# A change to a kernel

A Trainium2 kernel in Tile. Each change is traced through the code before it is run; then its result is given, and at the end why.

## The inputs

From the reference program:

~~~python
D_MODEL = 1024
BATCH = 1
SEQ = 512
DEPTH = 2
CTX_LEN = 256
GRID_W = 64
HEAD_DIM = 64
FOURIER_W = 256
FOURIER_GROUPS = 4
ATTN_HEADS = 6
ATTN_KV_HEADS = 2
ATTN_GROUP = ATTN_HEADS // ATTN_KV_HEADS
ATTN_W = ATTN_HEADS * HEAD_DIM
KV_W = ATTN_KV_HEADS * HEAD_DIM
RWKV_HEADS = 6
RWKV_W = RWKV_HEADS * HEAD_DIM
MIX_W = FOURIER_W + ATTN_W + RWKV_W
WINDOW = 128
BLOCK = 128
ROPE_BASE = 10000.0
DECAY_LORA = 64
ICLR_LORA = 64
GATE_LORA = 128
CONV_W = 3
FFN_DIM = 2752
N_MOD = 9
NORM_EPS = 1e-6
GN_EPS = 64e-5
IN_WIDTHS = (FOURIER_W, ATTN_W, KV_W, KV_W, RWKV_W, RWKV_W, RWKV_W, DECAY_LORA, DECAY_LORA, ICLR_LORA, ICLR_LORA, GATE_LORA)
IN_W = FOURIER_W + ATTN_W + 2 * KV_W + 3 * RWKV_W + 2 * DECAY_LORA + 2 * ICLR_LORA + GATE_LORA
kernel_name = 'hybrid_fourier_swa_rwkv7_prefix_dit'
_drawn_inputs = setup_inputs
def setup_inputs(seed: int = 0) -> dict:
    key = jax.random.key(seed)
    ks = jax.random.split(key, 32)
    L, D, F = DEPTH, D_MODEL, FFN_DIM
    f32 = jnp.float32
    def nrm(i, shape, scale):
        return jax.random.normal(ks[i], shape, f32) * scale
    return {
        'x': nrm(0, (BATCH, SEQ, D), 1.0),
        'c': nrm(1, (BATCH, D), 1.0),
        'ctx': nrm(2, (BATCH, CTX_LEN, D), 1.0),
        'c_ctx': nrm(3, (D,), 1.0),
        'mod_w': nrm(4, (L, D, N_MOD * D), 0.5 * D ** -0.5),
        'mod_b': nrm(5, (L, N_MOD * D), 0.02),
        'norm_g': 1.0 + nrm(6, (L, 6, D), 0.05),
        'ffn1_wi': nrm(7, (L, D, 2 * F), D ** -0.5),
        'ffn1_wo': nrm(8, (L, F, D), F ** -0.5),
        'mix_w_in': nrm(9, (L, D, IN_W), D ** -0.5),
        'mix_w_out': nrm(10, (L, MIX_W, D), MIX_W ** -0.5),
        'attn_sink': nrm(11, (L, ATTN_HEADS), 0.5),
        'rwkv_conv': nrm(12, (L, CONV_W, 3 * RWKV_W), 0.2).at[:, CONV_W // 2].add(1.0),
        'rwkv_w0': jax.random.uniform(ks[13], (L, 2, RWKV_W), f32, -6.0, 1.0),
        'rwkv_w2': nrm(14, (L, 2, DECAY_LORA, RWKV_W), 0.1),
        'rwkv_a0': nrm(15, (L, 2, RWKV_W), 0.5),
        'rwkv_a2': nrm(16, (L, 2, ICLR_LORA, RWKV_W), 0.5 * ICLR_LORA ** -0.5),
        'rwkv_g2': nrm(17, (L, GATE_LORA, RWKV_W), GATE_LORA ** -0.5),
        'rwkv_k_k': 0.85 + nrm(18, (L, RWKV_W), 0.05),
        'rwkv_k_a': 1.0 + nrm(19, (L, RWKV_W), 0.05),
        'rwkv_r_k': nrm(20, (L, RWKV_HEADS, HEAD_DIM), 0.1),
        'rwkv_ln_g': 1.0 + nrm(21, (L, RWKV_W), 0.05),
        'rwkv_ln_b': nrm(22, (L, RWKV_W), 0.02),
        'ffn2_wi': nrm(23, (L, D, 2 * F), D ** -0.5),
        'ffn2_wo': nrm(24, (L, F, D), F ** -0.5),
    }
def setup_inputs(seed=0):
    import zlib
    import numpy as np
    out = dict(_drawn_inputs(seed))
    spreads = {}
    factors = {'attn_sink': 64.0,
     'rwkv_w2': 4.426,
     'rwkv_k_k': 15.117,
     'rwkv_k_a': 3.852,
     'rwkv_ln_g': 13.609,
     'rwkv_ln_b': 33.991}
    for name, (base, spread) in spreads.items():
        noise = np.random.default_rng([zlib.crc32(name.encode()), seed]).standard_normal(out[name].shape)
        drawn = base * np.exp(spread * noise) if base else spread * noise
        out[name] = jnp.asarray(drawn.astype(out[name].dtype))
    for name, factor in factors.items():
        out[name] = (out[name] * factor).astype(out[name].dtype)
    return out
~~~

## The kernel

This version passes the check below. Parts that the changes do not touch are left out, as marked.

~~~python
from contextlib import ExitStack
import numpy as np
import concourse.bass as bass
import concourse.tile as tile
from concourse import mybir
F32 = mybir.dt.float32
F32R = mybir.dt.float32r
BF = mybir.dt.bfloat16
AF = mybir.ActivationFunctionType
OP = mybir.AluOpType
AX = mybir.AxisListType
PS = bass.MemoryType.PSUM
DR = bass.MemoryType.DRAM
D, S, CL, DEPTH, FFN = 1024, 512, 256, 2, 2752
NT = S + CL
# ... lines 16 to 18 left out
def r32(ap):
    return ap.bitcast(F32)
TOTAL = {True: 190.0, False: 190.0}
class Net:
# ... lines 23 to 30 left out
        self.dma = nc.sync.dma_start
        cp = self.cp
        self.ident = self.const("ident", [128, 128])
# ... lines 34 to 48 left out
    def pool(self, name, bufs=1, **k):
# ... lines 50 to 66 left out
        ps = self.pst.tile([128, 512], F32, name="pm", tag="m")
# ... lines 68 to 71 left out
    def cond(self):
# ... lines 73 to 76 left out
        sl = self.xp.tile([16, 128], F32, name="crow2", tag="prow", bufs=2)
        nc.scalar.activation(sl, rows, AF.Silu)
        ps = self.pst.tile([128, 512], F32, name="pm", tag="m")
# ... lines 80 to 98 left out
    def mod_steps(self, l, m, wp, pf):
        nc = self.nc
        self.mod_tiles(l)
        steps = []
        for h in range(2):
            cs = slice(m * D + h * 512, m * D + (h + 1) * 512)
# ... lines 105 to 113 left out
                    self.behind(nc.tensor.matmul(st["ps"][r], lhsT=self.cTz[:, 4 * q + g], rhs=w[:, g], start=(q == 0), stop=(q == 1),
                                     tile_position=(0, 32 * g)))
# ... lines 116 to 131 left out
    def mod(self, l, ms, stg):
        nc = self.nc
        self.mod_tiles(l)
        ps = self.pst.tile([128, 512], F32, name="pmod", tag="m")
# ... lines 136 to 158 left out
        pt = self.pst.tile([128, 4, 128], F32, name="pmT", tag="m")
# ... lines 160 to 173 left out
    def gate_row(self, l, n, m, s, half):
        nc = self.nc
        t = self.xp.tile([128, D], F32, name="grow" + s, tag="grow" + s, bufs=1)
        src = self.md[l][m][(0 if s == "l" else 1), :]
        self.dma(t, bass.AP(tensor=src.tensor, offset=src.offset, ap=[[0, 128], [1, D]]))
        gb = self.rows("gb")
        src = self.a["norm_g"][l, n]
        self.dma(gb, bass.AP(tensor=src.tensor, offset=src.offset, ap=[[0, 128], [1, D]]))
# ... lines 182 to 194 left out
    def new_h(self):
        self.hT = {}
        for s, n in (("l", S), ("c", CL)):
# ... lines 198 to 200 left out
    def prenorm(self, t, x, cols, xn):
# ... lines 202 to 208 left out
        if s == "l":
            self.pairs.append((i - 1) * 128)
        self.late.append([2, lambda: self.spread(s, i, cols[s])])
    def flush(self, rest=True):
        for e in self.late:
            e[0] -= 1
        while self.late and (rest or self.late[0][0] == 0):
            self.late.pop(0)[1]()
    def spread(self, s, i, cols):
# ... lines 218 to 221 left out
        for k2 in range(4):
            ps = self.pst.tile([128, 2, 256], F32, name="ptr", tag="a")
            f = self.xp.tile([128, 2, 256], F32, name="hf", tag="hf", bufs=2)
            for k in range(2):
                kt = 2 * k2 + k
                for j in range(2):
                    nc.tensor.transpose(ps[:, k, j * 128:(j + 1) * 128], pair[j][:, kt * 128:(kt + 1) * 128], self.ident)
# ... lines 229 to 231 left out
            nc.vector.tensor_sub(lo, f, r32(hi))
# ... lines 233 to 253 left out
    def split_w(self, srcs, shape):
# ... lines 255 to 258 left out
        for src in srcs:
            if len(shape) == 2:
                self.dma(t[i:i + src.shape[0]], src)
                i += src.shape[0]
            else:
                self.dma(t[:, :, i:i + src.shape[-1]], src)
                i += src.shape[-1]
        nc.scalar.copy(h, t)
        nc.vector.tensor_sub(o, t, r32(h))
        return h, o
    def prod(self, ps, w, s, c0, n):
        j = 0
        for kt in range(8):
            for wp, hp in ((0, "h"), (0, "o"), (1, "h")):
                self.nc.tensor.matmul(ps[:, :n], lhsT=w[wp][:, kt], rhs=self.hT[s, hp][:, kt, c0:c0 + n],
                                      start=(j == 0), stop=(j == 23))
                j += 1
    def ffn(self, l, wi, wo, toks, post, mods=(), early=None):
# ... lines 277 to 281 left out
        mods = list(mods)
        with self.pool("ffn", bufs=1) as fp:
# ... lines 284 to 287 left out
            for ci, ch in enumerate(chunks):
                g, units = [], []
                for c0, w in ch:
# ... lines 291 to 294 left out
                    units.append((w, ws))
                def gated(sg, cs, w, pg, pu):
                    if w == 64:
                        r = slice(64, 128)
                        nc.scalar.activation(sg[r, cs], pg[0:64], AF.Silu)
                        nc.vector.tensor_mul(sg[r, cs], sg[r, cs], pg[r])
                    else:
                        nc.scalar.activation(sg[:, cs], pg, AF.Silu)
                        nc.vector.tensor_mul(sg[:, cs], sg[:, cs], pu)
                parts = [("c", 0, CL)] if ctxs else []
                parts += [("l", c0, 256) for c0 in self.pairs] if ci == 0 else [("l", 0, S)]
                n = NT if ctxs else S
                sgs = [acc[t][:, :NT] for t in toks[-2:]] if ci == 0 else [None] * len(units)
                lat = {}
                for group in ([units] if ci == 0 else [[u] for u in units]):
                    for s, c0, m in (parts if ci == 0 else parts[::-1]):
                        if (s, c0) == ("l", self.pairs[1]):
                            self.flush()
                        for ui, (w, ws) in enumerate(units):
                            if (w, ws) not in group:
                                continue
                            if sgs[ui] is None:
                                sgs[ui] = fp.tile([128, NT], F32, name="sg", bufs=1)
# ... lines 318 to 321 left out
                            else:
                                if ui not in lat:
                                    lat[ui] = [self.pst.tile([128, 512], F32, name="pg", tag="a") for _ in ws]
                                ps = [p[:, c0:c0 + m] for p in lat[ui]]
                            for p, wx in zip(ps, ws):
                                self.prod(p, wx, s, c0, m)
                            o = S if s == "c" else c0
                            gated(sg, slice(o, o + m), w, ps[0], ps[-1])
                for sg, (w, ws) in zip(sgs, units):
                    gh = fp.tile([128, NT], F32R, name="gh", bufs=5)
                    if w == 64:
                        r = slice(64, 128)
                        nc.scalar.copy(gh[r, :n], sg[r, :n])
                        nc.vector.tensor_sub(sg[r, :n].bitcast(F32R), sg[r, :n], r32(gh[r, :n]))
                        nc.scalar.copy(gh[0:64, :n], sg[r, :n])
                        go = None
                    else:
                        go = fp.tile([128, NT], F32R, name="go", bufs=5)
                        nc.scalar.copy(gh[:, :n], sg[:, :n])
                        nc.vector.tensor_sub(go[:, :n], sg[:, :n], r32(gh[:, :n]))
                    g.append((gh, go))
                ww = [self.split_w([wo[c0:c0 + w, :]] * (128 // w), [128, D]) for c0, w in ch]
                todo = []
                for (gh, go), (wh, wl) in zip(g, ww):
                    if go is None:
                        todo += [(gh, wh, slice(0, 128)), (gh, wl, slice(64, 128))]
                    else:
                        todo += [(x, y, slice(0, 128)) for x, y in ((gh, wh), (go, wh), (gh, wl))]
                if mods:
                    mods.pop(0)(rp)
                for t in toks:
                    t0 = t[1] * 128 + (S if t[0] == "c" else 0)
                    for hf in range(2):
                        cs = slice(hf * 512, hf * 512 + 512)
                        ps = self.pst.tile([128, 512], F32, name="po", tag="b")
                        for n, (x, y, r) in enumerate(todo):
                            nc.tensor.matmul(ps, lhsT=x[r, t0:t0 + 128], rhs=y[r, cs], start=(n == 0), stop=(n == len(todo) - 1))
                        if ci == 0:
                            nc.scalar.copy(acc[t][:, cs], ps)
                        else:
                            nc.vector.tensor_add(acc[t][:, cs], acc[t][:, cs], ps)
# ... lines 363 to 365 left out
            if early:
                sg = fp.tile([128, NT], F32, name="sg", bufs=1)
                early(sg)
                self.flush()
    def early_keys(self, l, raw):
        nc = self.nc
        win = self.a["mix_w_in"][l].rearrange("(k p) c -> p k c", p=128)
        self.kcd = self.dp.tile([128, NT], F32, name=f"kcd{l}")
        for p in range(3):
            w = self.split_w([win[:, :, 1280 + 128 * p:1408 + 128 * p]], [128, 8, 128])
            ps = self.pst.tile([128, 512], F32, name="pc", tag="c")
            self.prod(ps, w, "c", 0, CL)
            nc.scalar.copy(raw[:, p * CL:(p + 1) * CL], ps[:, :CL])
        self.dma(self.kcd, raw)
    def mixer(self, l, need_ctx):
        nc, tc, a = self.nc, self.tc, self.a
        self.l = l
        self.need_ctx = need_ctx
        win = a["mix_w_in"][l].rearrange("(k p) c -> p k c", p=128)
        hT = self.hT
        with self.pool("mixo", bufs=1) as mo:
            self.mo = mo
            self.sink = mo.tile([128, 2, 6], F32, name="sink")
            sk = a["attn_sink"][l]
            self.dma(self.sink[:, 0], bass.AP(tensor=sk.tensor, offset=sk.offset, ap=[[0, 128], [1, 6]]))
            nc.vector.tensor_scalar(self.sink[:, 1], self.sink[:, 0], -1.0, None, op0=OP.mult)
            lng = mo.tile([102, 384], F32, name="lng")
            g2t = mo.tile([128, 384], F32, name="g2t")
            self.dma(g2t, a["rwkv_g2"][l])
            pc = self.pcol[l]
            sel = mo.tile([128, 3, 6], F32, name="sel")
            self.dma(sel, a["sel"])
            self.zgd = self.dp.tile([128, NT], F32, name=f"zgd{l}")
            self.mixd = self.dp.tile([128, 6, NT], F32, name=f"mixd{l}")
            self.part = [[self.dp.tile([128, D], F32, name=f"part{l}_{j}_{i}") for i in range(6)] for j in range(2)]
            pcs = mo.tile([128, 2, 3, 12], F32, name="pcs")
            self.rw = dict(lng=lng, g2t=g2t, pcs=pcs, sel=sel)
            self.bvd = self.dp.tile([128, 3, NT], F32, name=f"bvd{l}")
            self.vtd = self.dp.tile([2, 64, 12, 3, 64], F32, name=f"vtd{l}")
            self.qd = self.dp.tile([128, 3, NT], F32, name=f"qd{l}")
# ... lines 406 to 412 stand in the diff
                self.rp, self.ring = rp, (3, 3)
                kappa = float(np.exp(np.float64(-0.5)))
                self.at = lambda shape, name="at": pi.tile(shape, F32, name=name, tag="at", bufs=5)
                def load(c0):
                    return self.split_w([win[:, :, c:c + w] for c, w in (c0 if isinstance(c0, list) else [(c0, 128)])], [128, 8, 128])
                def proj(c0, ctxs=True, pcx=None):
                    w = load(c0)
                    pl = pi.tile([128, 512], F32, name="pil", tag="pil", bufs=2)
                    for c in (0, 256) if pcx is not None else (0,):
                        self.prod(pl[:, c:], w, "l", c, 256 if pcx is not None else S)
                    if ctxs and pcx is None:
                        pcx = pi.tile([128, 512], F32, name="pic", tag="pic", bufs=1)
                        self.prod(pcx, w, "c", 0, CL)
                    return pl, pcx[:, :CL] if ctxs else None
                self.mark('inp')
                t, kkt, rk = (rp.tile([102, w], F32, name=x, bufs=1) for x, w in (("selT", 384), ("kkt", 384), ("rk", NT)))
# ... lines 429 to 435 left out
                def unit_keys():
                    parts = ((0, 512), (512, 256))
                    ss = [self.at([128, 512]) for _ in parts]
                    for p in range(3):
                        sq = rp.tile([128, NT], F32, name="sqk", tag="t3", bufs=2)
# ... lines 441 to 447 left out
                    for p in range(3):
                        kn = rp.tile([128, NT], F32, name=f"kn{p}", bufs=1)
                        for c0, w in parts:
                            ps = self.at([128, 512])
                            nc.tensor.matmul(ps[:, :w], lhsT=kkt[96:102, p * 128:(p + 1) * 128], rhs=rk[:, c0:c0 + w], start=True, stop=True)
                            nc.vector.tensor_mul(kn[:, c0:c0 + w], ck[p][:, c0:c0 + w], ps[:, :w])
                        kns.append(kn)
                def conv(i, cv, ctxs, pcx=None):
                    pl, pcx = proj(896 + 128 * i, ctxs=ctxs, pcx=pcx)
                    w = [pc[:, 48 + 9 * j + i:49 + 9 * j + i] for j in range(3)]
                    for ps, c in ((pl, cv[:, :S]), (pcx, cv[:, S:])):
# ... lines 459 to 464 left out
                n = NT if need_ctx else S
                ck = []
                kc = rp.tile([128, NT], F32, name="kc", tag="t3", bufs=2)
                self.dma(kc, self.kcd)
                for p in range(3):
                    ck.append(conv(3 + p, rp.tile([128, NT], F32, name=f"ck{p}", bufs=1), True, pcx=kc[:, p * CL:(p + 1) * CL]))
                unit_keys()
                self.fourier(l, proj, need_ctx)
                self.mark('inp')
                qp = inner.enter_context(self.pool("prep", side="right"))
                self.qp = qp
                bones, tri, a2t = (qp.tile([128, w], F32, name=x, bufs=1) for x, w in (("bones", 128), ("tri", 256), ("a2t", 384)))
# ... lines 477 to 480 left out
                oka, hka = (qp.tile([128, 3], F32, name=x, bufs=1) for x in ("oka", "hka"))
                nc.vector.tensor_scalar(oka, pc[:, 84:87], -0.5, 1.0, op0=OP.mult, op1=OP.add)
                nc.vector.tensor_scalar(hka, pc[:, 84:87], 0.5, None, op0=OP.mult)
                ha0 = qp.tile([128, 6], F32, name="ha0", bufs=1)
                nc.vector.tensor_scalar(ha0, pc[:, 75:81], 0.5, None, op0=OP.mult)
                tw, w2t = ([qp.tile([65, w], F32, name=f"{x}{z}", bufs=1) for z in range(2)] for x, w in (("tw", NT), ("w2t", 384)))
# ... lines 487 to 489 left out
                pl, pcx = proj(2048)
                for z in range(2):
                    nc.scalar.activation(tw[z][0:64, :S], pl[z * 64:(z + 1) * 64], AF.Tanh)
                    nc.scalar.activation(tw[z][0:64, S:], pcx[z * 64:(z + 1) * 64], AF.Tanh)
                    nc.gpsimd.memset(tw[z][64:65], 1.0)
                pl, pcx = proj(2176)
                za = qp.tile([128, NT], F32, name="za", bufs=1)
                nc.vector.tensor_copy(za[:, :S], pl)
                nc.vector.tensor_copy(za[:, S:], pcx)
                pl, pcx = proj(2304, ctxs=need_ctx)
                zg = rp.tile([128, NT], F32, name="zg", tag="t3", bufs=2)
                nc.scalar.activation(zg[:, :S], pl, AF.Tanh, scale=0.5)
                if need_ctx:
                    nc.scalar.activation(zg[:, S:], pcx, AF.Tanh, scale=0.5)
                nc.gpsimd.tensor_scalar(zg[:, :n], zg[:, :n], 0.5, 0.5, op0=OP.mult, op1=OP.add)
                self.dma(self.zgd[:, :n], zg[:, :n])
                rs = [conv(p, qp.tile([128, NT], F32, name=f"r{p}", bufs=1), need_ctx) for p in range(3)]
                parts = ((0, 512), (512, 256))
                def operands(z):
                    sg = qp.tile([128, 6, 384], F32, name="sg", bufs=1)
                    for t in range(6):
                        ps = self.at([128, 384])
# ... lines 512 to 514 left out
                    zs = slice(z * 64, z * 64 + 64)
                    inc = slice(1, 65) if z == 0 else slice(0, 64)
                    exc = slice(0, 64) if z == 0 else slice(1, 65)
                    one, tot = (0, 64) if z == 0 else (64, 0)
                    c64 = lambda x: x.rearrange("q (c t) -> q c t", t=64)
                    for p in range(3):
                        ep = qp.tile([128, 12, 65], F32, name="ep", bufs=2)
                        em, av, kd, at = (qp.tile([128, NT], F32, name=x, tag="op", bufs=6) for x in ("em", "av", "kd", "at"))
                        nc.gpsimd.memset(ep[:, :, one:one + 1], 1.0)
                        for c0, w in parts:
                            ps = self.at([128, 512])
# ... lines 526 to 530 left out
                        nc.scalar.copy(pcs[:, z, p], ep[:, :, tot])
                        for c0, w in parts:
                            ps = self.at([128, 512])
                            nc.tensor.matmul(ps[:, :w], lhsT=a2t[zs, p * 128:(p + 1) * 128], rhs=za[zs, c0:c0 + w], start=True, stop=True)
                            nc.scalar.activation(av[:, c0:c0 + w], ps[:, :w], AF.Tanh, bias=ha0[:, 3 * z + p:3 * z + p + 1], scale=0.5)
                        nc.vector.tensor_mul(c64(at), c64(kns[p]), ep[:, :, exc])
                        self.dma(self.opd[z, 0, :, p], at)
# ... lines 538 to 544 left out
                        rt = qp.tile([128, NT], F32, name="rt", tag="op", bufs=6)
# ... lines 546 to 549 left out
                self.qkv(l, proj, need_ctx)
                self.mark('inp')
                for p in range(3):
                    r = rs[p]
                    v = conv(6 + p, qp.tile([128, NT], F32, name="v", bufs=1), True)
                    vk = rp.tile([128, 6, 2, 64], F32, name="vk", tag="t3", bufs=2)
                    for t0, w in ((0, 4), (4, 2)):
                        ps = self.at([128, 4, 128])
                        for t in range(w):
                            nc.tensor.transpose(ps[:, t], v[:, (t0 + t) * 128:(t0 + t + 1) * 128], self.ident)
                        nc.scalar.copy(vk[:, t0:t0 + w].rearrange("q t h f -> q t (h f)"), ps[:, :w])
# ... lines 561 to 565 left out
                    for c0, w in ((0, 512), (512, 256))[:2 if need_ctx else 1]:
                        ps = self.at([128, 512])
# ... lines 568 to 570 left out
            self.rwkv(l, need_ctx)
    def qkv(self, l, proj, need_ctx):
        self.mark('qkv')
        nc, at, rp, qp = self.nc, self.at, self.rp, self.qp
        wm, kf, vt = self.att
        cos = qp.tile([128, S], F32, name="cos", bufs=1)
        sin = qp.tile([128, S], F32, name="sin", bufs=1)
        perm = qp.tile([128, 128], F32, name="perm", bufs=1)
        self.dma(cos, self.a["ropec"])
        self.dma(sin, self.a["ropes"])
        self.dma(perm, self.a["perm"])
        def rope(ps, dst):
            raw = qp.tile([128, S], F32, name="raw", bufs=2)
            nc.scalar.copy(raw, ps)
            p2 = at([128, S])
            nc.tensor.matmul(p2, lhsT=perm, rhs=raw, start=True, stop=True)
            nc.vector.tensor_mul(dst, raw, cos)
# ... lines 588 to 595 stand in the diff
        nc.scalar.copy(vf[:, S:], pcx)
        for t0, n in ((0, 4), (4, 2)):
            p = at([128, 4, 128])
            for t in range(n):
                nc.tensor.transpose(p[:, t], vf[:, (t0 + t) * 128:(t0 + t + 1) * 128], self.ident)
            nc.vector.tensor_copy(vt[:, t0:t0 + n], p[:, :n])
        for i in range(3):
            pl, pcx = proj([(256 + 64 * i, 64), (256 + 64 * (3 + i), 64)], ctxs=need_ctx)
            q = rp.tile([128, NT], F32, name="q", tag="t3", bufs=2)
            rope(pl, q[:, :S])
            if need_ctx:
# ... lines 607 to 637 stand in the diff
                elif b > 0:
                    nc.vector.tensor_add(sl[:, :128], sl[:, :128], wm[:, 0])
                else:
                    nc.vector.tensor_add(sl[:, 128:256], sl[:, 128:256], wm[:, 1])
                nc.vector.tensor_reduce(mx[:, 1:2], sl[:, :nl], axis=AX.X, op=OP.max)
# ... lines 643 to 649 stand in the diff
            nc.scalar.activation(den[:, 1:2], self.sink[:, 0, h:h + 1], AF.Exp, bias=nm)
            dn = den[:, 3:4]
            nc.vector.tensor_add(dn, den[:, 0:1], den[:, 1:2])
            if lat:
# ... lines 654 to 683 stand in the diff
    def fourier(self, l, proj, need_ctx):
        self.mark('fou')
        nc, tc, at = self.nc, self.tc, self.at
        nt = 6 if need_ctx else 4
        with self.pool("fou", side="right") as fp:
            ch = fp.tile([128, 256], F32, name="chan")
            self.dma(ch, self.a["dftc"])
            tl = fp.tile([128, 2, 4, S], F32, name="dftl")
            self.dma(tl, self.a["dftl"])
            if need_ctx:
                tcx = fp.tile([128, 2, 2, CL], F32, name="dftx")
                self.dma(tcx, self.a["dftx"])
            oh, ol = (fp.tile([128, 2, NT], F32R, name=n) for n in ("oh", "ol"))
            for g in range(2):
                f = fp.tile([128, NT], F32, name="f", bufs=2)
                pl, pcx = proj(128 * g, ctxs=need_ctx)
                nc.scalar.copy(f[:, :S], pl)
                if need_ctx:
                    nc.scalar.copy(f[:, S:], pcx)
                zz = fp.tile([128, nt, 256], F32, name="zz")
                for t in range(0, nt, 2):
                    p = at([128, 2, 256])
                    for j in range(2):
                        nc.tensor.matmul(p[:, j], lhsT=f[:, (t + j) * 128:(t + j + 1) * 128], rhs=ch, start=True, stop=True)
                    nc.scalar.copy(zz[:, t:t + 2], p)
                for s, t0, n, tab in (("l", 0, 4, tl), ("c", 4, 2, None)):
                    if s == "c":
                        if not need_ctx:
# ... lines 712 to 714 left out
                    p = at([128, 512])
                    k = 0
                    for t in range(n):
                        for cs in range(2):
                            nc.tensor.matmul(p[:, :w], lhsT=zz[:, t0 + t, cs * 128:(cs + 1) * 128], rhs=tab[:, cs, t],
                                             start=(k == 0), stop=(k == 2 * n - 1))
                            k += 1
                    cs = slice(t0 * 128, t0 * 128 + w)
                    nc.scalar.copy(oh[:, g, cs], p[:, :w])
                    nc.vector.tensor_sub(ol[:, g, cs], p[:, :w], r32(oh[:, g, cs]))
            ws = [self.split_w([self.a["mix_w_out"][l, k * 128:(k + 1) * 128]], [128, D]) for k in range(2)]
            for t in range(nt):
                ts = slice(t * 128, t * 128 + 128)
                for hf in range(2):
                    cs = slice(hf * 512, hf * 512 + 512)
                    p = at([128, 512])
                    todo = [(x[:, k, ts], ws[k][w][:, cs]) for k in range(2) for x, w in ((oh, 0), (ol, 0), (oh, 1))]
# ... lines 732 to 734 left out
                    (nc.vector.tensor_copy if hf else nc.scalar.copy)(o, p)
                    self.dma(self.part[0][t][:, cs], o)
    def rwkv(self, l, need_ctx):
# ... lines 738 to 741 left out
        with self.pool("rw", bufs=1) as rp, self.pool("psr", bufs=1, space=PS) as pp:
            pa = lambda shape: pp.tile(shape, F32, name="pa", tag="pa", bufs=2)
            pb = lambda shape: pp.tile(shape, F32, name="pb", tag="pb", bufs=2)
            pz = lambda shape: pp.tile(shape, F32, name="pz", tag="pz", bufs=1)
            at = lambda shape: pp.tile(shape, F32, name="at", tag="at", bufs=2)
# ... lines 747 to 755 left out
            lo, hi = slice(0, 64), slice(64, 128)
            halves = ((0, lo), (1, hi))
# ... lines 758 to 761 left out
            QB = rp.tile([128, 12, 128], F32, name="QB")
            for t in (*AtB, *BtB, DX[0], QB, DX[1]):
                nc.gpsimd.memset(t, 0.0)
            for t in KI:
                nc.gpsimd.tensor_copy(t, self.ident[:, None, :].to_broadcast([128, 4, 128]))
            pace = {"work": 0.0, "next": 0.0, "busy": False}
            def mm(o, w, r, st=True, sp=True):
                inst = nc.tensor.matmul(o, lhsT=w, rhs=r, start=st, stop=sp)
                k, m, n = w.shape[0], int(np.prod(w.shape[1:])), int(np.prod(r.shape[1:]))
                pace["work"] += 4 * max(m, n / 2 if k == m == 64 else n) / 2400
                if not pace["busy"] and pace["work"] >= pace["next"]:
                    pace["busy"], self.anchor = True, inst
                    lab = self.lab
                    pump(pace["work"] / total)
                    self.mark(lab)
                    pace["busy"], self.anchor = False, None
# ... lines 778 to 781 left out
            def stage_a(gi, z, t0, want_y):
                self.mark(f"A{gi}")
                W = 128 if want_y else 64
                MG = rp.tile([128, 3, 4, 2, 128], F32, name="MG", bufs=3)
                HB = self.hp.tile([128, 4096], F32, name="HB", tag=("hlh", "hlo")[gi % 2])
                BL, AA = (HB[:, i:i + 1536].rearrange("q (p c n) -> q p c n", p=3, c=4) for i in (0, 1536))
                LAB = HB[:, 3072:3840].rearrange("q (u n) -> q u n", n=64)
                HC = self.hp.tile([128, 2048], F32, name="HC", tag=("hch", "hco")[gi % 2])
                pcs = R["pcs"][:, z, :, t0 // 64:t0 // 64 + 4]
                for p in range(3):
                    op = [self.opd[z, j, :, p, t0:t0 + 256] for j in range(4)]
                    At, Bt, Kt = AtB[p], BtB[p], KI[p]
                    for h, rr in halves:
                        self.dma(At[rr, :, rr], c4(op[0])[rr])
                        self.dma(Bt[rr, :, rr], c4(op[1])[rr])
                        self.dma(Kt[rr, :, halves[1 - h][1]], c4(op[2])[rr])
# ... lines 798 to 802 left out
                    for h, rr in halves:
                        nc.scalar.copy(MG[rr, p, :, h, :W], MR[rr, :, :W])
                    msk = lambda m, rr, n: cst[m][rr, z][:, None, :].to_broadcast([rr.stop - rr.start, 4, n])
                    al = slice(0, 128)
                    ps = pa([128, 4, 64])
                    for c in range(4):
                        for h, rr in halves:
                            mm(ps[rr, c], Bt[rr, c, rr], At[rr, c, rr])
                    nc.scalar.copy(LAB[:, 4 * p:4 * p + 4], ps)
                    ps = pa([128, 4, 128])
                    for c in range(4):
                        mm(ps[:, c], At[:, c], Kt[:, c])
                    nc.vector.tensor_mul(AA[:, p], ps, msk("mka", al, 128))
                    ps = pa([128, 4, 128])
                    for c in range(4):
                        mm(ps[:, c, :W], Bt[:, c], MR[:, c, :W])
                    nc.scalar.copy(BL[:, p, :, :64], ps[:, :, :64])
                    if want_y:
                        nc.vector.tensor_mul(BL[:, p, :, 64:], ps[:, :, 64:], msk("mkb", al, 64))
                    ps = pa([128, 4, 128])
                    for c in range(4):
                        for h, rr in halves:
                            mm(ps[halves[1 - h][1], c, :W], Kt[rr, c, halves[1 - h][1]], MR[rr, c, :W])
                    for h, rr in halves:
                        ro = halves[1 - h][1]
                        nc.scalar.copy(MG[ro, p, :, h, :64], ps[ro, :, :64])
                        if want_y:
                            nc.vector.tensor_mul(MG[ro, p, :, h, 64:], ps[ro, :, 64:], msk("mkb", ro, 64))
                sets[gi] = dict(MG=MG, AA=AA, BL=BL, LAB=LAB, tmp=HB[:96, 3840:], HB=HB, HC=HC)
            def stage_v(gi, t0):
                zt = newZ(gi)
                for h, rr in halves:
                    self.dma(zt[halves[1 - h][1], :, :, h, :], self.vtd[h, :, t0 // 64:t0 // 64 + 4])
            def stage_b(gi, z):
                self.mark(f"B{gi}")
                G = sets[gi]
                LAB = G["LAB"]
                HC = G["HC"]
                NM = HC[:, :768].rearrange("q (u n) -> q u n", n=64)
                LB, XB = (HC[:96, i:i + 256].rearrange("q (t s) -> q t s", t=16) for i in (768, 1024))
                nc.gpsimd.tensor_mul(NM, LAB, cst["mko"][:, z][:, None, :].to_broadcast([128, 12, 64]))
                dg = G["HB"][:, 3840:4032].rearrange("q (u b) -> q u b", b=16)
# ... lines 845 to 854 left out
                tmp = G["tmp"]
                e = nc.vector
                for k in range(15):
                    n, w = 15 - k, k + 1
                    if z == 0:
                        ro, co, i = slice(k + 1, 16), slice(0, w), k
                    else:
                        ro, co, i = slice(0, n), slice(n, 16), n
                    tv = tmp[:, :n * w].rearrange("p (a b) -> p a b", b=w)
                    e.tensor_mul(tv, LB[:, i, ro][:, :, None].to_broadcast([96, n, w]),
                                 XB[:, i, co][:, None, :].to_broadcast([96, n, w]))
                    e.tensor_add(XB[:, ro, co], XB[:, ro, co], tv)
# ... lines 867 to 870 left out
                for h, rr in halves:
                    nc.vector.tensor_mul(X[rr, :, rr].rearrange("q u (j b) -> q u j b", b=16),
                                         dg[rr][:, :, None, :].to_broadcast([64, 12, 4, 16]),
                                         cst["blk"][rr][:, None, :, None].to_broadcast([64, 12, 4, 16]))
                G.update(NM=NM, D=X)
            def stage_c(gi, z, want_y):
                self.mark(f"C{gi}")
                G = sets[gi]
                MG, D, AA, BL, NM = (G[n] for n in ("MG", "D", "AA", "BL", "NM"))
                W = 128 if want_y else 64
                for u0 in (0, 6):
                    ps = pb([128, 6, 64])
                    for u in range(6):
                        for h, rr in halves:
                            mm(ps[rr, u], NM[rr, u0 + u], D[rr, u0 + u, rr])
                    for h, rr in halves:
                        nc.scalar.copy(QB[rr, u0:u0 + 6, rr], ps[rr])
                def prod(w, r, p):
                    ps = pb([128, 4, 128])
# ... lines 890 to 911 stand in the diff
            def chain(gi, z, t0, want_y, more):
                self.mark(f"ch{gi}")
                MG, zt = sets[gi]["MG"], newZ(gi)
                order = list(range(4)) if z == 0 else [3, 2, 1, 0]
                for h, rr in halves:
                    dst = zt[rr, order[0], :, h, :]
                    if gi < 2:
                        nc.gpsimd.memset(dst, 0.0)
                    else:
                        nc.gpsimd.tensor_copy(dst, carry[z][rr])
                for si, c in enumerate(order):
                    if si == 3 and not more:
                        break
                    ps = pz([128, 3, 64])
                    for p in range(3):
                        for h, rr in halves:
                            mm(ps[rr, p], MG[:, p, c, h, 0:64], zt[:, c, p, h, :])
                    if si == 3:
                        carry[z] = rp.tile([128, 3, 64], F32, name=f"S{z}", bufs=1)
                        nc.scalar.copy(carry[z], ps)
                        break
                    zn = zt[:, order[si + 1]]
                    nc.scalar.copy(zn[lo, :, 0, :], ps[lo])
                    nc.vector.tensor_copy(zn[hi, :, 1, :], ps[hi])
                if want_y:
# ... lines 937 to 939 left out
                    for p0, n in ((0, 2), (2, 1)):
                        ps = pz([128, 2, 4, 64])
                        for p in range(n):
                            for c in range(4):
                                for h, rr in halves:
                                    mm(ps[rr, p, c], zt[:, c, p0 + p, h, :], MG[:, p0 + p, c, h, 64:128])
                        dst = ys[t0][:, p0:p0 + n].rearrange("q p (c t) -> q p c t", t=64)
                        if first:
                            nc.scalar.copy(dst, ps[:, :n])
                        else:
                            nc.vector.tensor_add(dst, dst, ps[:, :n])
            def readout(gi, t0, o=0):
                self.mark('read')
                ts = slice(t0, t0 + 256)
                HB = sets[gi]["HB"][:, o:]
                three = lambda x: x.rearrange("q (p n) -> q p n", p=3)
                if o:
                    y = three(sets[gi]["HC"][:, :768])
# ... lines 958 to 964 left out
                for p0, n in ((0, 2), (2, 1)):
                    ps = pz([128, 2, 256])
                    for p in range(n):
                        mm(ps[:, p], cst["cen"], y[:, p0 + p])
# ... lines 969 to 971 left out
                for p in range(3):
                    mm(ps[96:102], sel[:, p], sq[:, p], p == 0, p == 2)
                rs = HB[96:102, 1792:2048]
                nc.scalar.activation(rs, ps[96:102], AF.Sqrt, bias=gneps[96:102], scale=1.0 / 64)
                nc.vector.reciprocal(rs, rs)
                for p in range(3):
                    ps = pz([128, 2, 256])
                    mm(ps[:, 0], R["lng"][96:102, p * 128:(p + 1) * 128], rs)
                    mm(ps[:, 1], R["g2t"][:, p * 128:(p + 1) * 128], zg)
                    nc.vector.tensor_mul(sq[:, p], y[:, p], ps[:, 0])
                    nc.vector.scalar_tensor_tensor(sq[:, p], sq[:, p], pc[:, 90 + p:91 + p], bn[:, p], op0=OP.add, op1=OP.add)
                    nc.vector.tensor_mul(sq[:, p], sq[:, p], ps[:, 1])
                self.dma(self.mixd[:, 3:, ts], sq)
            groups = [(0, S, need_ctx, True), (1, S, need_ctx, True), (0, 0, True, True), (1, 256, True, True),
                      (0, 256, True, False), (1, 0, True, False)]
            def pre(gi):
                z, t0, wy, _ = groups[gi]
# ... lines 989 to 995 stand in the diff
            stack = ExitStack()
            mods, outs = [], [(hf, t) for hf in range(2) for t in order]
            mp = stack.enter_context(self.pool("mods", side="right"))
            for ll, ms in ((l, (5, 6, 7, 8)), (l + 1, range(5))):
                for m in ms:
                    if ll < DEPTH:
                        mods += self.mod_steps(ll, m, mp, pf)
            nu, ne, no = len(units), len(mods), len(outs)
            fl = {}
            total = TOTAL[need_ctx]
            def atts(n):
                while units and nu - len(units) < n:
                    units.pop(0)()
            def pump(x):
                pace["next"] = pace["work"] + 1.0
                atts(x / 0.8 * nu)
                nf = x * (ne * 2 / 3 + 2 * no)
                while mods and (ne - len(mods)) * 2 / 3 < nf:
                    mods.pop(0)()
                if mods:
                    return
                if "op" not in fl:
                    stack.close()
# ... lines 1019 to 1025 stand in the diff
            for gi, (z, t0, wy, more) in enumerate(groups):
                stage_c(gi, z, wy)
                chain(gi, z, t0, wy, more)
                if gi == 1 and need_ctx:
                    self.dma(yd, ys.pop(S))
                if gi in done:
                    readout(gi, done[gi])
                if gi == 4 and need_ctx:
                    readout(gi, S, 2048)
                if gi + 2 < 6:
                    pre(gi + 2)
            pump(2.0)
            stack.close()
    def split_mix(self, rp, src, n, bufs):
        nc = self.nc
        x = rp.tile([128, n, 128], F32, name="om", bufs=bufs)
        self.dma(x, src)
        m = rp.tile([128, n, 128], F32R, name="omh", bufs=bufs)
        nc.scalar.copy(m, x)
        lo = x.bitcast(F32R)
        nc.gpsimd.tensor_sub(lo, x, r32(m))
        return m, lo
    def out_part(self, hf, t, fl, pf):
        self.mark('outp')
        nc, rp, wo = self.nc, fl["op"], self.a["mix_w_out"][self.l]
        cs = slice(hf * 512, hf * 512 + 512)
        if hf not in fl:
            fl[hf] = []
            for i in range(3):
                x = rp.tile([128, 512], F32, name="ostg", bufs=2)
                self.dma(x[0:64], wo[256 + 64 * i:320 + 64 * i, cs])
                self.dma(x[64:128], wo[448 + 64 * i:512 + 64 * i, cs])
                w = [rp.tile([128, 512], F32R, name=f"ow{i}{j}") for j in range(2)]
                nc.scalar.copy(w[0], x)
                nc.vector.tensor_sub(w[1], x, r32(w[0]))
                fl[hf].append(w)
        m = self.split_mix(rp, self.mixd[:, :3, t * 128:t * 128 + 128], 3, 2)
        o = rp.tile([128, 512], F32, name="oo", bufs=1)
        self.dma(o, self.part[0][t][:, cs])
        ps = pf([128, 512])
# ... lines 1066 to 1071 left out
        self.dma(self.part[1][t][:, cs], o)
    def out_proj(self, l, need_ctx, post, before):
# ... lines 1074 to 1076 left out
        with self.pool("outp") as rp:
            toks = (CTX if need_ctx else []) + [LAT[i] for i in (2, 3, 0, 1)]
            held = []
            def fetch(t):
                t0 = t[1] * 128 + (S if t[0] == "c" else 0)
                m = self.split_mix(rp, self.mixd[:, 3:, t0:t0 + 128], 3, 3)
                o = rp.tile([128, D], F32, name="o", bufs=3)
                self.dma(o, self.part[1][t0 // 128])
                held.append((m, o))
# ... lines 1086 to 1088 left out
            for i, t in enumerate(toks):
                if i + 2 < len(toks):
                    fetch(toks[i + 2])
                m, o = held[i]
                for hf in range(2):
                    cs = slice(hf * 512, hf * 512 + 512)
                    ps = self.pst.tile([128, 512], F32, name="po", tag="b")
                    n = 0
                    for k in range(3):
                        for g, w in ((0, 0), (1, 0), (0, 1)):
                            nc.tensor.matmul(ps, lhsT=m[g][:, k], rhs=ws[k][w][:, cs], start=(n == 0), stop=(n == 8))
                            n += 1
                    nc.vector.tensor_add(o[:, cs], o[:, cs], ps)
# ... lines 1102 to 1106 left out
        ps = st.enter_context(self.pool("ps", bufs=1, space=PS))
        bufs = {"a": 4, "b": 2, "c": 1, "m": 1}
        class PT:
            def tile(self, shape, dt, name, tag):
                return ps.tile(shape, dt, name=name, tag=tag, bufs=bufs[tag])
# ... lines 1112 to 1115 left out
        self.rp, self.ring = st.enter_context(self.pool("ring", side="right")), (3, 6)
# ... lines 1117 to 1120 left out
            def tile(self, shape, dt, name, tag):
                return rp.tile(shape, dt, name=name, tag=tag, bufs=net.ring[0])
# ... lines 1123 to 1191 left out
def consts():
    f = np.float32
    c = {"ident": np.eye(128, dtype=f)}
    n_freq = 16
    inv = (f(10000.0) ** (-np.arange(n_freq, dtype=f) / f(n_freq))).astype(f)
    row = np.repeat(np.arange(S // 64), 64).astype(f)
    col = np.tile(np.arange(64), S // 64).astype(f)
# ... lines 1199 to 1209 left out
    cc, cs = dft(64)
    z = np.zeros((64, 64))
    c["dftc"] = np.concatenate([np.block([[cc, z], [z, cc]]), np.block([[cs, z], [z, cs]])], 1).astype(f)
    for nm, n in (("dftl", S), ("dftx", CL)):
# ... lines 1214 to 1216 left out
    same = (q // 64) == (k // 64)
# ... lines 1218 to 1238 left out
def build(inputs, stop=None):
# ... lines 1240 to 1247 left out
    out = nc.dram_tensor("out_0_dram", (1, S, D), F32, kind="ExternalOutput").ap()
# ... lines 1249 to 1256 left out
~~~

## The check

Each version is built for the chip and then run in the instruction-level simulator with its race detector on. The run must end, and the outputs must be finite and agree with the reference within bounds. A version can fail by a data race, a semaphore race, a deadlock, NaN or inf, wrong values, a read of memory that it has not written, or a refusal by the build. The simulator fills memory that was never written with NaN and refuses most reads of bytes that still belong to an earlier tile. Tile gives a tile its slot at its first write; tiles of one tag take their slots in the order in which the code first writes them, while other ready work may be reordered; a deadlock over slots is found when the kernel is built.

## Change 1, to the kernel above

~~~diff
--- before.py
+++ after.py
@@ -406,7 +406,7 @@
             self.opd = self.dp.tile([2, 4, 128, 3, NT], F32, name=f"opd{l}")
             wm = mo.tile([128, 2, 128], F32, name="wm")
             self.dma(wm, a["wmask"])
-            kf = mo.tile([128, NT], F32, name="kf")
+            kf = [mo.tile([128, NT], F32R, name=f"k{x}") for x in ("0", "1", "l")]
             vt = mo.tile([128, 6, 128], F32, name="vt")
             self.att = (wm, kf, vt)
             with self.pool("ring", side="right") as rp, self.pool("psi", bufs=1, space=PS) as pi, ExitStack() as inner:
@@ -588,8 +588,14 @@
             nc.vector.tensor_mul(raw, p2, sin)
             nc.gpsimd.tensor_add(dst, dst, raw)
         pl, pcx = proj(640)
-        rope(pl, kf[:, :S])
-        nc.scalar.copy(kf[:, S:], pcx)
+        ks = qp.tile([128, NT], F32, name="ks", tag="op", bufs=6)
+        rope(pl, ks[:, :S])
+        nc.scalar.copy(ks[:, S:], pcx)
+        for kv in range(2):
+            rr = slice(kv * 64, kv * 64 + 64)
+            for h in range(2):
+                nc.scalar.copy(kf[kv][h * 64:h * 64 + 64], ks[rr])
+            nc.vector.tensor_sub(kf[2][rr], ks[rr], r32(kf[kv][rr]))
         vf = rp.tile([128, NT], F32, name="vf", tag="t3", bufs=2)
         pl, pcx = proj(768)
         nc.scalar.copy(vf[:, :S], pl)
@@ -607,31 +613,45 @@
                 nc.scalar.copy(q[:, S:], pcx)
             n = NT if need_ctx else S
             self.dma(self.qd[:, i, :n], q[:, :n])
-    def attention(self, need_ctx, at):
-        nc, ap = self.nc, self.mo
+    def attention(self, need_ctx, at, ap):
+        nc = self.nc
         wm, kf, vt = self.att
         steps, held = [], {}
+        def blocks(b):
+            return (max(b - 1, 0), min(b + 2, 4)) if b < 4 else (0, 0)
+        def queries(b, i):
+            t = ap.tile([128, 2, 128], F32, name="q", bufs=2)
+            src = self.qd[:, i, b * 128:b * 128 + 128].rearrange("(v p) n -> p v n", v=2)
+            for h in range(2):
+                self.dma(t[h * 64:h * 64 + 64], src)
+            q = ap.tile([128, 2, 128], F32R, name="qs", bufs=2)
+            nc.scalar.copy(q, t)
+            for v in range(2):
+                rr = slice(64 - v * 64, 128 - v * 64)
+                nc.gpsimd.tensor_sub(q[rr, v], t[rr, v], r32(q[rr, v]))
+            held["q"] = q
         def scores(b, i, kv):
             self.mark('att')
+            if kv == 0:
+                queries(b, i)
             lat = b < 4
-            b0, b1 = (max(b - 1, 0), min(b + 2, 4)) if lat else (0, 0)
+            b0, b1 = blocks(b)
             nl = (b1 - b0) * 128
             n = nl + CL
             r = slice(kv * 64, kv * 64 + 64)
             h = kv * 3 + i
-            if kv == 0:
-                q = ap.tile([128, 128], F32, name="q", bufs=2)
-                self.dma(q, self.qd[:, i, b * 128:b * 128 + 128])
-                held["q"] = q
-            q = held["q"][r]
+            q = held["q"][:, kv]
+            def prod(ps, cs):
+                nc.tensor.matmul(ps, lhsT=q, rhs=kf[kv][:, cs], start=True, stop=False)
+                nc.tensor.matmul(ps, lhsT=q[r], rhs=kf[2][r, cs], start=False, stop=True)
             den = ap.tile([128, 4], F32, name="den", bufs=2)
             mx = ap.tile([128, 3], F32, name="mx", bufs=2)
             sc = at([128, CL])
-            nc.tensor.matmul(sc, lhsT=q, rhs=kf[r, S:], start=True, stop=True)
+            prod(sc, slice(S, NT))
             nc.vector.tensor_reduce(mx[:, 0:1], sc, axis=AX.X, op=OP.max)
             if lat:
                 sl = at([128, 384])
-                nc.tensor.matmul(sl[:, :nl], lhsT=q, rhs=kf[r, b0 * 128:b1 * 128], start=True, stop=True)
+                prod(sl[:, :nl], slice(b0 * 128, b1 * 128))
                 if b > 0 and b < 3:
                     v = sl.rearrange("p (x k) -> p x k", k=128)[:, 0:3:2]
                     nc.vector.tensor_add(v, v, wm)
@@ -643,7 +663,7 @@
                 nc.vector.tensor_max(mx[:, 0:1], mx[:, 0:1], mx[:, 1:2])
             nm = mx[:, 2:3]
             nc.vector.tensor_scalar(nm, mx[:, 0:1], -0.125, self.sink[:, 1, h:h + 1], op0=OP.mult, op1=OP.min)
-            p = ap.tile([128, 640], F32, name="pr", bufs=2)
+            p = ap.tile([128, 640], F32, name="pr", bufs=3)
             nc.scalar.activation(p[:, nl:n], sc, AF.Exp, bias=nm, scale=0.125, accum_out=den[:, 0:1])
             if lat:
                 nc.scalar.activation(p[:, :nl], sl[:, :nl], AF.Exp, bias=nm, scale=0.125, accum_out=den[:, 2:3])
@@ -654,30 +674,33 @@
                 nc.vector.tensor_add(dn, dn, den[:, 2:3])
             nc.vector.reciprocal(dn, dn)
             nc.gpsimd.tensor_scalar(p[:, :n], p[:, :n], dn, None, op0=OP.mult)
-            held[b, i, kv] = p, list(range(b0, b1)) + [4, 5]
-        def outputs(b, i, kv):
+            held[b, i, kv] = p
+        def outputs(b, i):
             self.mark('attv')
-            p, kbs = held.pop((b, i, kv))
-            r = slice(kv * 64, kv * 64 + 64)
-            pb = ap.tile([128, 640], F32, name="ptb", bufs=1)
-            for j0 in range(0, len(kbs), 4):
-                w = min(4, len(kbs) - j0)
+            b0, b1 = blocks(b)
+            kbs = list(range(b0, b1)) + [4, 5]
+            n = len(kbs)
+            ps = [held.pop((b, i, kv)) for kv in range(2)]
+            pb = ap.tile([128, 10, 128], F32, name="ptb", bufs=1)
+            for j0 in range(0, 2 * n, 4):
+                w = min(4, 2 * n - j0)
                 pt = at([128, 4, 128])
-                for j in range(w):
-                    nc.tensor.transpose(pt[:, j], p[:, (j0 + j) * 128:(j0 + j + 1) * 128], self.ident)
-                (nc.scalar.copy if j0 else nc.vector.tensor_copy)(
-                    pb[:, j0 * 128:(j0 + w) * 128], pt.rearrange("q a b -> q (a b)")[:, :w * 128])
+                for j in range(j0, j0 + w):
+                    nc.tensor.transpose(pt[:, j - j0], ps[j // n][:, j % n * 128:j % n * 128 + 128], self.ident)
+                (nc.scalar.copy if j0 == 4 else nc.vector.tensor_copy)(pb[:, j0:j0 + w], pt[:, :w])
             o = at([128, 128])
             for j, kb in enumerate(kbs):
-                nc.tensor.matmul(o[r], lhsT=vt[:, kb, r], rhs=pb[:, j * 128:(j + 1) * 128],
-                                 start=(j == 0), stop=(j == len(kbs) - 1))
+                for kv in range(2):
+                    r = slice(kv * 64, kv * 64 + 64)
+                    nc.tensor.matmul(o[r], lhsT=vt[:, kb, r], rhs=pb[:, kv * n + j], start=(j == 0), stop=(j == n - 1))
             ob = ap.tile([128, 128], F32, name="ob", bufs=2)
-            nc.scalar.copy(ob[r], o[r])
-            self.dma(self.mixd[r, i, b * 128:b * 128 + 128], ob[r])
-        units = [(b, i, kv) for b in ((4, 5, 0, 1, 2, 3) if need_ctx else range(4)) for i in range(3) for kv in range(2)]
+            nc.scalar.copy(ob, o)
+            self.dma(self.mixd[:, i, b * 128:b * 128 + 128], ob)
+        units = [(b, i) for b in ((4, 5, 0, 1, 2, 3) if need_ctx else range(4)) for i in range(3)]
         for j, u in enumerate(units + [None]):
             if u:
-                steps.append(lambda u=u: scores(*u))
+                for kv in range(2):
+                    steps.append(lambda u=u, kv=kv: scores(*u, kv))
             if j:
                 steps.append(lambda u=units[j - 1]: outputs(*u))
         return steps
@@ -890,22 +913,19 @@
                     for c in range(4):
                         mm(ps[:, c, :W], w[:, 4 * p + c], r[:, c, :W])
                     return ps[:, :, :W]
-                U = {}
                 for p in range(3):
                     nc.scalar.copy(BL[:, p, :, :W], prod(D, BL[:, p], p))
-                    U[p] = BL[:, p]
+                U = [G["HC"][:, 1280:1792].rearrange("q (c n) -> q c n", c=4)]
+                U += [rp.tile([128, 4, 128], F32, name=f"U{p}", bufs=1) for p in (1, 2)]
                 for it in range(3):
                     for p in range(3):
-                        ps = prod(QB, U[p], p)
-                        U[p] = rp.tile([128, 4, 128], F32, name="U", bufs=3)
+                        ps = prod(QB, U[p] if it else BL[:, p], p)
                         nc.vector.tensor_add(U[p][:, :, :W], ps, BL[:, p, :, :W])
                 for p in range(3):
                     ps = [pb([128, 4, 128]) for _ in halves]
                     for c in range(4):
-                        for d in range(2):
-                            for h, rr in halves:
-                                ro = halves[h ^ d][1]
-                                mm(ps[h][ro, c, :W], AA[rr, p, c, ro], U[p][rr, c, :W])
+                        for h, rr in halves:
+                            mm(ps[h][:, c, :W], AA[rr, p, c], U[p][rr, c, :W])
                     for h in range(2):
                         nc.vector.tensor_add(MG[:, p, :, h, :W], MG[:, p, :, h, :W], ps[h][:, :, :W])
             ys = {}
@@ -989,7 +1009,7 @@
                 stage_a(gi, z, t0, wy)
                 stage_v(gi, t0)
                 stage_b(gi, z)
-            units = self.attention(need_ctx, at)
+            units = self.attention(need_ctx, at, rp)
             done = {4: 256, 5: 0}
             yd = self.dp.tile([128, 3, 256], F32, name=f"yd{l}")
             order = [4, 5, 0, 1, 2, 3] if need_ctx else [0, 1, 2, 3]
@@ -1019,7 +1039,7 @@
                     fl["op"] = stack.enter_context(self.pool("outp", side="right"))
                 while outs and ne * 2 / 3 + 2 * (no - len(outs)) < nf:
                     hf, t = outs.pop(0)
-                    atts(12 * order.index(t) + 13)
+                    atts(9 * order.index(t) + 11)
                     self.out_part(hf, t, fl, pf)
             pre(0)
             pre(1)
~~~

### Trace

1. The diff, in order.
- `kf` becomes three F32R tiles `k0`, `k1`, `kl` of [128, 768] in pool `mo`.
- `qkv`: keys go to `ks` (pool `qp`, tag `op`, six slots), then are spread and split into `kf`.
- `attention` takes a pool `ap`; `queries` loads and splits q (`q`, `qs`, two slots each); scores become two F32R matmuls through `prod`.
- Tag `pr` goes from two slots to three.
- `outputs` covers both kv of a unit; `ptb` is [128, 10, 128]; `units` are (b, i); each unit gives two score steps and one output step.
- `stage_c`: `U` becomes a view of `HC` plus two single-slot tiles; the AA product contracts over 128 rows.
- The call passes `rp`; the pacing becomes `atts(9 * order.index(t) + 11)`.

2. Keys. `nc.scalar.copy(kf[kv][h * 64:h * 64 + 64], ks[rr])` runs four times: `k0` holds rounded head 0 in both halves, `k1` rounded head 1 in both halves. The subtraction gives `kl` rows 0-63 the residue of head 0 and rows 64-127 that of head 1. `ks` is written in full first, by `rope(pl, ks[:, :S])` and `nc.scalar.copy(ks[:, S:], pcx)`. The two SBUF inputs of the subtraction, `ks[rr]` and `kf[kv][rr]`, start in the same quadrant, which is what the Trainium skill's Vector page asks for. All 384 rows of the three tiles have a writer.

3. Queries. The source `"(v p) n -> p v n"` is in DRAM and gives [64, 2, 128]; the two DMAs fill both halves of `t`, so t[h*64+p, v] is row v*64+p of q. After the copy, v=0 has its residue put in rows 64-127 and v=1 in rows 0-63. For kv=0, `q` against `kf[0]` gives hi·Khi on rows 0-63 plus lo·Khi on rows 64-127; then `q[r]`, rows 0-63, still holds hi and meets `kl` rows 0-63. For kv=1 the hi half is rows 64-127, which is `r`. The three products are right. GpSimd touches only SBUF here.

4. Do the two matmuls of `prod` write one bank from row tiles that could run together? The first uses all 128 rows, so its row groups include those of the second; they also belong to one accumulation group with start on the first only. The next group goes to another tile, and two live tiles never share a bank; a slot of `at` is reused only once its old tile has had its last use. Closed.

5. `stage_c`. Does the view `HC[:, 1280:1792]` overlap live data? Printed HC users are NM 0:768, LB 768:1024, XB 1024:1280, and `readout`'s `HC[:, :768]` after the stage. 1792 is below 2048. Lines 845 to 854 and 867 to 870 are left out. For `it == 0` the operand is `BL[:, p]`, so `U` is written before it is read. Within an iteration `U[p]` is rewritten after the matmuls of `prod(QB, U[p], p)` consumed it, and the vector add needs their result. The AA product before wrote both row halves `ro` from `AA[rr, p, c, ro]`; now `AA[rr, p, c]` has all 128 columns and one matmul writes both halves. h=0 and h=1 use different tiles, so different banks. Closed.

6. Pacing. Steps through the output of unit j number 2(j+2) + (j+1) = 3j+5. For block k the last unit is j = 3k+2, giving 9k+11. It agrees with `atts(9 * order.index(t) + 11)`. For the last block the count is one pair beyond the end, and `while units` stops it.

7. Tag `pr`, three slots. The step order is s(u0,0), s(u0,1), s(u1,0), s(u1,1), out(u0), s(u2,0), s(u2,1), out(u1). `held[b, i, kv] = p` keeps each tile until `held.pop((b, i, kv))` in `outputs`, whose transposes are the last readers. Slots:
- s(u0,0): slot 1. s(u0,1): slot 2. s(u1,0): slot 3.
- s(u1,1): a fourth tile, first written by `nc.scalar.activation(p[:, nl:n], sc, AF.Exp, ...)`. Its slot comes free only when out(u0)'s transposes of `ps[0]` have run.
Those transposes come later in the code. The old order was s, s, out, s, out, which keeps two tiles live with two slots. Can the later transposes be placed ahead of the waiting exponential? Other ready work may be reordered, so the question is whether they are ready.

8. What the transposes need. Each writes `pt = at([128, 4, 128])`, in tag `at`, which in `rwkv` is `pp.tile(shape, F32, name="at", tag="at", bufs=2)`. Tiles of one tag are first written in code order, so `sc` and `sl` of s(u1,1) take their slots before this `pt`.
- Context unit (b = 4 or 5): `lat` is false, only `sc` is taken. The second `at` slot goes to `pt`; n = 2, so one `pt` holds all four transposes. They run, the `pr` slot is released and the exponential proceeds. This closes for the context pairs, on reordering alone.
- Latent unit (b < 4): `sc = at([128, CL])` and `sl = at([128, 384])` are both live. `sc` is read last by the first exponential, `sl` by `nc.scalar.activation(p[:, :nl], sl[:, :nl], ...)`. Both write `p`, which has no slot. So both `at` slots stay held.

9. The circle for the first latent unit after another. With `need_ctx`, unit (5,2) is followed by (0,0). At s((0,0),1) live `pr` tiles are (5,2,0), (5,2,1), (0,0,0): three. The exponential waits for a `pr` slot; that waits for out(5,2)'s transposes; those wait for an `at` slot; both are held by `sc` and `sl`; these wait for the exponential. Could the slots be taken in another order? `pt` cannot overtake `sc` and `sl` in tag `at`, and the fourth `pr` tile cannot precede itself. Could s((0,0),1) take `sl` late? `sl` also comes before the exponential by data: `nm` depends on `mx[:, 0:1]`, which takes the maximum with the reduction of `sl`. So `sl` must be written before the exponential. No order avoids it.

10. Without `need_ctx` the same happens between (0,0) and (0,1). A slot over `q`, `qs`, `den` or `mx` adds nothing: `queries` runs once per unit and its tiles are consumed by the scores themselves. `ptb` at one slot of 5120 bytes follows the outputs in order.

11. Weighing. Key and query splitting, `stage_c` and the pacing count hold on the printed lines; SBUF space cannot be totalled. The three-slot `pr` with four tiles live, joined to two `at` slots both held by `sc` and `sl`, closes a cycle on every schedule at the first latent unit. Tile finds a slot deadlock at build. The forecast is a deadlock.

Verdict before the run: it deadlocks (chance of passing: 4 in 100).

### Result

The version deadlocked.

~~~text
DeadlockException: Deadlock detected!
Tile at_7755 (needed by I-7756, InstMatmult from kernel.py::689) is waiting for a slot of tag 'at' (without tag= or offset=, a tile's tag is its name) of pool 'psr' (bufs=2); all of that tag's slots are held by at_7710, at_7714.
Tile qs_8217 (needed by I-8218, InstTensorCopy from kernel.py::628) is waiting for a slot of tag 'qs' (without tag= or offset=, a tile's tag is its name) of pool 'rw' (bufs=2); all of that tag's slots are held by qs_7873, qs_8038.
Tile q_8689 (needed by I-8690, InstDMACopy from kernel.py::626) is waiting for a slot of tag 'q' (without tag= or offset=, a tile's tag is its name) of pool 'rw' (bufs=2); all of that tag's slots are held by q_8214, q_8432.
Tile pr_7721 (needed by I-7722, InstActivation from kernel.py::667) is waiting for a slot of tag 'pr' (without tag= or offset=, a tile's tag is its name) of pool 'rw' (bufs=3); all of that tag's slots are held by pr_7444, pr_7505, pr_7647.
Tile ow00_10180 (needed by I-10182, InstTensorCopy from kernel.py::1079) is waiting for a slot of tag 'ow00' (without tag= or offset=, a tile's tag is its name) of pool 'outp' (bufs=1); all of that tag's slots are held by ow00_9255.
Tile ostg_10191 (needed by I-10192, InstDMACopy from kernel.py::1076) is waiting for a slot of tag 'ostg' (without tag= or offset=, a tile's tag is its name) of pool 'outp' (bufs=2); all of that tag's slots are held by ostg_10177, ostg_10184.
Tile ow10_10187 (needed by I-10189, InstTensorCopy from kernel.py::1079) is waiting for a slot of tag 'ow10' (without tag= or offset=, a tile's tag is its name) of pool 'outp' (bufs=1); all of that tag's slots are held by ow10_9262.
Tile oo_9627 (needed by I-9628, InstDMACopy from kernel.py::1084) is waiting for a slot of tag 'oo' (without tag= or offset=, a tile's tag is its name) of pool 'outp' (bufs=1); all of that tag's slots are held by oo_9472.
[cut]
~~~

## Trying a fix

Steps 7 to 9 found it: pr_7721 is the fourth live `pr` tile against pr_7444, pr_7505 and pr_7647, while at_7710 and at_7714 are `sc` and `sl`, keeping transpose target at_7755 out. Running `outputs` between the next unit's two scores leaves three live; no slot is added.

~~~diff
--- before.py
+++ after.py
@@ -700,8 +700,9 @@
         for j, u in enumerate(units + [None]):
             if u:
-                for kv in range(2):
-                    steps.append(lambda u=u, kv=kv: scores(*u, kv))
+                steps.append(lambda u=u: scores(*u, 0))
             if j:
                 steps.append(lambda u=units[j - 1]: outputs(*u))
+            if u:
+                steps.append(lambda u=u: scores(*u, 1))
         return steps
     def fourier(self, l, proj, need_ctx):
~~~

Live `pr` tiles now peak at three: two of the old unit and the first of the new; its output frees two before `scores(*u, 1)`. `held["q"]` survives the output step. Output j ends at step 3j+4, so 9k+11 still covers it, one step early at most. No space is added. What weighs against it is a fault the deadlock hid: SBUF totals, or left-out users of `HC` columns 1280 to 1792. Chance of passing: 80 in 100.

The patched version passed the check.

The run confirms that the reordered steps remove the slot deadlock. The patch cures the fault and adds no slot; the patched version was not run on a chip. It gives up having both scores of the next unit queued ahead of `outputs`. "Output j ends at step 3j+4" is false for the last unit, which ends at 3j+3; `9 * order.index(t) + 11` covers both. A fourth `pr` slot would also remove this cycle, at 2560 bytes more per partition; it was not run, and the printed lines do not show whether SBUF has the room.

## Why change 1 failed

Tiles of one tag are first written in code order, by the check's own text, so a step that frees a slot of one tag cannot pass an earlier step that waits for that slot while its tiles hold every slot of another tag that the freeing step needs. Before the change these lines were protected by the order score, score, output, score, output: two `p` tiles were live at most, and tag `pr` had two slots.

On a chip. The build stops while the instructions are being ordered, so no program exists and nothing reaches a chip.

The trace in hindsight. The trace's forecast was right. Step 9 decided it, resting on the slot count of step 7 and the two `at` tiles of step 8. One false detail stands in step 1: "the AA product contracts over 128 rows". The operand is `AA[rr, p, c]` with `rr` 64 rows, so it contracts over 64 and its output spans 128 rows; step 5 reads the output correctly. Step 9's unit, (0,0) after (5,2), is likely, since the message gives no unit. Step 5 left lines 845 to 854 and 867 to 870 open. The patched version keeps the `HC` view, the key and query split and `9 * order.index(t) + 11`, so those doubts are settled for this check.

To carry over. When steps are regrouped so that a tile stays live across several steps, count the live tiles at each point against `bufs`. Where they exceed it, check whether the steps that free them need a slot of a tag whose slots are all held by tiles that wait on the missing slot.
